# A change to a kernel

A Trainium2 kernel in Tile. Each change is traced through the code before it is run; then its result is given, and at the end why.

## The inputs

From the reference program:

~~~python
D_MODEL = 1024
BATCH = 1
SEQ = 512
DEPTH = 1
HG_HEADS = 8
HG_DK = 128
HG_DV = D_MODEL // HG_HEADS
HG_CHUNK = 32
NSA_HEADS = 8
NSA_GROUPS = 2
NSA_REP = NSA_HEADS // NSA_GROUPS
NSA_DK = 128
NSA_DV = 128
CMP_BLOCK = 32
CMP_STRIDE = 16
CMP_HIDDEN = 128
SLC_BLOCK = 64
SLC_TOPK = 16
WINDOW = 512
Q_BLOCK = 64
FORCE_SCORE = 1e4
REL_BUCKETS = 32
REL_MAX_DIST = 128
N_GROUPS = 4
EXP_PER_GROUP = 8
N_EXPERTS = N_GROUPS * EXP_PER_GROUP
TOPK_IN_GROUP = 2
D_EXPERT = D_MODEL // 2
MOE_BLOCK = 128
ALPHA = (2 * DEPTH) ** 0.25
BETA = (8 * DEPTH) ** -0.25
SPLITS = (HG_HEADS * HG_DK, HG_HEADS * HG_DK, HG_HEADS * HG_DV, HG_HEADS * HG_DV,
          NSA_HEADS * NSA_DK,
          NSA_GROUPS * NSA_DK, NSA_GROUPS * NSA_DV,
          NSA_GROUPS * NSA_DK, NSA_GROUPS * NSA_DV,
          NSA_GROUPS * NSA_DK, NSA_GROUPS * NSA_DV,
          3 * NSA_HEADS, D_MODEL, D_MODEL)
D_IN = sum(SPLITS)
CHUNK = 64
N_MIXERS = 4
N_HEADS = 16
HEAD_DIM = D_MODEL // N_HEADS
def setup_inputs(seed=0):
    out = dict(first_inputs(seed))
    for name, value in second_inputs(seed + 1).items():
        if name != "x":
            out[name + "_2"] = value
    return out
def setup_inputs(seed=0):
    import zlib
    import numpy as np
    out = dict(_drawn_inputs(seed))
    spreads = {}
    factors = {'b_in': 5.6,
     'hg_lb_logits': 4.167,
     'hg_norm_w': 4.765,
     'cmp_pos_k': 8.0,
     'cmp_w1_k': 3.786,
     'cmp_b1_k': 64.0,
     'cmp_w2_k': 4.246,
     'cmp_pos_v': 6.76,
     'cmp_b1_v': 34.875,
     'rel_bias': 3.037,
     'router_grp_b': 22.815,
     'router_exp_b': 16.789}
    for name, (base, spread) in spreads.items():
        noise = np.random.default_rng([zlib.crc32(name.encode()), seed]).standard_normal(out[name].shape)
        drawn = base * np.exp(spread * noise) if base else spread * noise
        out[name] = __import__('jax').numpy.asarray(drawn.astype(out[name].dtype))
    for name, factor in factors.items():
        out[name] = (out[name] * factor).astype(out[name].dtype)
    return out
~~~

## The kernel

This version passes the check below. Parts that the changes do not touch are left out, as marked.

~~~python
import math
from contextlib import ExitStack, contextmanager
import numpy as np
import concourse.bass as bass
import concourse.tile as tile
from concourse import mybir
from concourse.masks import make_identity
F32 = mybir.dt.float32
F32R = mybir.dt.float32r
BF = mybir.dt.bfloat16
I32 = mybir.dt.int32
U8 = mybir.dt.uint8
# ... lines 13 to 15 left out
PSUM = bass.MemoryType.PSUM
# ... lines 17 to 25 left out
    def tile(self, shape, dtype, **kw):
        size = 4 * math.prod(shape[1:])
        n = self.least or (64 if size >= 512 else None)
        return self.pool.tile(shape, dtype, align_bytes=n, **kw)
# ... lines 30 to 33 left out
def consts(g, pool, wpool):
# ... lines 35 to 37 left out
    g.ones = pool.tile([128, 128], F32, name="ones")
    nc.gpsimd.memset(g.ones, 1.0)
# ... lines 40 to 43 left out
    g.ws = WS(g, wpool, 3, 4)
class Parts:
    def __init__(self, tiles, h):
        self.tiles, self.h = tiles, h
    def __getitem__(self, ix):
        return self.tiles[ix[1] // self.h][(ix[0], ix[1] % self.h) + ix[2:]]
class WS:
# ... lines 51 to 58 left out
    def half(self, rv, a, b, pin=None):
# ... lines 60 to 63 left out
        with tc.issue_after(pin[0].ins) if pin else ExitStack():
            self.last_hi = nc.scalar.activation(hi, rv, AF.Copy)
        with tc.issue_after(pin[1].ins) if pin else ExitStack():
            self.last = nc.vector.tensor_tensor(lo, rv, hi.bitcast(F32), op=ALU.subtract)
# ... lines 68 to 74 left out
def mm3(nc, ps, terms):
    n = len(terms)
    for i, (lh, ll, rh, rl) in enumerate(terms):
        nc.tensor.matmul(ps, lh, rh, start=(i == 0), stop=False)
        nc.tensor.matmul(ps, lh, rl, start=False, stop=False)
        last = nc.tensor.matmul(ps, ll, rh, start=False, stop=(i == n - 1))
    return last
# ... lines 82 to 84 left out
        for ps, t in zip(pss, terms):
# ... lines 86 to 89 left out
def split(g, hi, lo, src, tmp=None):
    g.nc.scalar.activation(hi, src, AF.Copy)
# ... lines 92 to 102 left out
def transposed(g, pool, pp, x, dg, sc, sh, hi, lo, ptags):
    nc = g.nc
    for k0 in range(0, 8, len(ptags)):
        ps = [pp.tile([128, 4, 128], F32, name="tps", tag=t, bufs=b) for t, b in ptags[:8 - k0]]
        for i in range(4):
            for k, p in enumerate(ps):
# ... lines 109 to 149 left out
def route_state(g, pool):
    nc = g.nc
    r = g.route = G()
    r.row = pool.tile([128, 2, 4], F32, name="row")
# ... lines 154 to 157 left out
    r.at = pool.tile([128, 32], I32, name="at")
    r.obase = pool.tile([128, 1], F32, name="obase")
    r.pidx = iota(g, pool, [128, 1], [[0, 1]], "pidx", 1)
class Front:
    def __init__(self, g, pool, work, pp, ptags, x1d, cols, mods, w_rg, w_re, b_rg, b_re):
        nc = g.nc
        self.g, self.pool, self.work, self.pp, self.ptags, self.x1d = g, pool, work, pp, ptags, x1d
# ... lines 165 to 194 left out
    def sums(self):
        nc, g = self.g.nc, self.g
        for k in range(8):
            nc.tensor.matmul(self.lps[:, 4:6], g.ones, self.w_r[:, k], start=(k == 0), stop=(k == 7))
        nc.vector.tensor_copy(self.uv[:, 0], self.lps[:, 4])
        nc.vector.tensor_tensor(self.uv[:, 1], self.lps[:, 5], self.b_r, op=ALU.add)
    def logits(self, i, x):
        g, pool, pp = self.g, self.work, self.pp
# ... lines 203 to 221 left out
    def high(self, i, x, n):
# ... lines 223 to 225 left out
        nc.scalar.activation(g.nhi[:, i], n, AF.Copy)
# ... lines 227 to 233 left out
def router(g, f, pp, ptag, pbufs):
# ... lines 235 to 257 left out
    m1, _, oh1 = first_max(ing, 8, "a")
    in2 = rp.tile([128, 4, 8], F32, name="in2")
    nc.vector.scalar_tensor_tensor(in2, oh1, -3e38, ing, op0=ALU.mult, op1=ALU.add)
    m2, _, oh2 = first_max(in2, 8, "b")
    OH = rp.tile([128, 2, 4, 32], F32, name="OH")
    for j, oh in enumerate((oh1, oh2)):
# ... lines 264 to 281 left out
    nc.vector.tensor_tensor_scan(cum, g.ones[:, 0:32], nb, 0.0, op0=ALU.mult, op1=ALU.add)
# ... lines 283 to 292 left out
    nc.vector.tensor_reduce(r.row, OH, axis=AX.X, op=ALU.add)
    def rest(pool):
        x, ok, dx = (rp.tile([128, 1], F32, name=n) for n in ("swx", "swo", "swd"))
        le, at = gt[:, :, 0], gt[:, :, 1]
# ... lines 297 to 301 left out
        nc.vector.tensor_scalar(x, x, -float(SWAP), ok, op0=ALU.add, op1=ALU.mult)
        nc.vector.tensor_scalar(dx, x, -1.0, None, op0=ALU.mult)
        nc.vector.tensor_scalar(x, x, float(SWAP), None, op0=ALU.add)
        nc.vector.tensor_scalar(at, r.iot[:, 0:32], x, None, op0=ALU.is_equal)
        nc.vector.scalar_tensor_tensor(at, r.iot[:, 0:32], float(SWAP), at, op0=ALU.is_equal, op1=ALU.subtract)
# ... lines 307 to 314 left out
        for q, first in enumerate((x64, 64.0 * SWAP)):
            nc.vector.tensor_scalar(ro, r.row, first, None, op0=ALU.subtract)
# ... lines 317 to 319 left out
        nc.vector.scalar_tensor_tensor(r.row, ro, dx, r.row, op0=ALU.mult, op1=ALU.add)
        nc.vector.tensor_scalar(x64, ok, -64.0, 64.0, op0=ALU.mult, op1=ALU.add)
        nc.vector.tensor_scalar(ro, r.row, 2047.5, None, op0=ALU.is_gt)
        nc.vector.scalar_tensor_tensor(r.row, ro, x64, r.row, op0=ALU.mult, op1=ALU.add)
        nc.vector.tensor_copy(r.rowi, r.row)
# ... lines 325 to 347 left out
class Stream:
    def __init__(self, g, w1, w3, w2):
        self.g, self.w, self.raws, self.ring, self.n, self.regs = g, (w1, w3, w2), {}, [], 0, {}
# ... lines 351 to 367 left out
    def fetch(self, e, j, h):
        if (e, j, h) in self.raws:
# ... lines 370 to 372 left out
        sync, ws = self.g.nc.sync, self.g.ws
        kind, n = self.place()
        if kind == "parts":
            t = [ws.pool.tile([128, 1024], F32, tag=x, name=x + "raw", bufs=ws.nhi) for x in ("whi", "wlo")]
            for q in range(2):
                self.last = sync.dma_start(t[q], v[:, 1024 * q:1024 * q + 1024])
        else:
            u = (ws.raw(1, 2048)[:, 0] if kind == "raw" else
                 kind.tile([128, 2048], F32, tag="xraw", name="xraw", bufs=n))
            self.last = sync.dma_start(u, v)
            t = [u[:, 0:1024], u[:, 1024:2048]]
        self.raws[e, j, h] = t
UP = ((0, 0), (1, 0), (0, 1), (1, 1))
def t2_early(g, pool, w1, w3, w2):
    st = g.stream = Stream(g, w1, w3, w2)
    st.add(pool, 5)
    st.add("raw", g.ws.nraw)
# ... lines 390 to 392 left out
def t2_ahead(g):
    st = g.stream
    for n in LATE:
        st.add(g.es2.enter_context(sbuf(g.tc, name="t2late%d" % n, bufs=1, side="right", reuse_waits="tile")), n)
    st.add("parts", g.ws.nhi)
# ... lines 398 to 400 left out
def t2(g, yscr, x1d, g2, ln2g_, ln2b_, ahead):
    nc, tc, ws, r, st = g.nc, g.tc, g.ws, g.route, g.stream
    alloc, raws = st.alloc, st.raws
    es = g.es2
    with es:
        pp = es.enter_context(tc.tile_pool(name="t2p", bufs=1, space=PSUM))
        ee = es.enter_context(ExitStack())
        eg = ee.enter_context(sbuf(tc, name="t2g", bufs=1, side="right"))
        def gather(nblk, base, between=None):
            n = nblk * 64
            rb = eg.tile([128, 2, 4], F32, name="rb", tag="rb", bufs=2)
            if isinstance(base, int):
                nc.vector.tensor_scalar(rb, r.row, float(-base), None, op0=ALU.add)
            else:
                nc.vector.tensor_scalar(rb, r.row, base, None, op0=ALU.subtract)
            oh = eg.tile([128, 4, n], F32R, name="oh", tag="oh%d" % nblk, bufs=1)
            for i in range(4):
                o1 = eg.tile([128, 256], F32, name="o1", tag="o1", bufs=1)[:, :n]
                nc.vector.tensor_scalar(o1, r.iot[:, :n], rb[:, 0, i:i + 1], None, op0=ALU.is_equal)
                last = nc.vector.scalar_tensor_tensor(oh[:, i], r.iot[:, :n], rb[:, 1, i:i + 1], o1,
                                                      op0=ALU.is_equal, op1=ALU.add)
            if between is not None:
                with tc.issue_after(last.ins):
                    between()
            xg = eg.tile([128, 8 * nblk, 64], F32, name="xg", tag="xg%d" % nblk, bufs=2 if nblk > 1 else 1)
            def step(s):
# ... lines 427 to 434 left out
                for k in range(8 // nblk):
                    dst, src = xg[:, 8 * s + k * nblk:8 * s + k * nblk + nblk], ps[:, k * nblk:k * nblk + nblk]
                    sc, sh = (g.cols2[:, q, 8 // nblk * s + k:8 // nblk * s + k + 1] for q in range(2))
                    if k % 2:
                        nc.vector.tensor_scalar(dst, src, sc, sh, op0=ALU.mult, op1=ALU.add)
                    else:
                        nc.scalar.activation(dst, src, AF.Identity, scale=sc, bias=sh)
            return xg.rearrange("p (k b) n -> p k b n", b=nblk), step
        def up(xs, raw, together=True):
            pss = [pp.tile([128, 512], F32, name="A", tag="A", bufs=3) for _ in xs]
# ... lines 445 to 466 left out
        def down(sgs, raw, stores):
            yps = [pp.tile([128, 512], F32, name="yp", tag="yp", bufs=2) for _ in sgs]
# ... lines 469 to 476 left out
            for yp, store in zip(yps, stores):
# ... lines 478 to 481 left out
                else:
                    for nh in range(2):
                        p = slice(64 * nh, 64 * nh + 64)
# ... lines 485 to 498 left out
        def store_at(row):
            if row == 29 * 64:
                return y29.append
            if 1920 <= row < 2048:
                return ylast[row - 1920:row - 1856]
            return lambda y: nc.gpsimd.dma_start(yscr[row:row + 64].rearrange("r (h n) -> h r n", h=2), y)
        xgs, y29 = {}, []
        def raw(e):
            def get(j, h):
                st.fetch(e, j, h)
                return raws.pop((e, j, h))
# ... lines 510 to 522 left out
        def onehot_last():
            rb = eg.tile([128, 2, 4], F32, name="rb", tag="rb", bufs=2)
            nc.vector.tensor_scalar(rb, r.row, -30.0 * 64, None, op0=ALU.add)
            oh = eg.tile([128, 4, 128], F32, name="ohl", tag="oh4", bufs=1)
            for i in range(4):
                o1 = eg.tile([128, 256], F32, name="o1", tag="o1", bufs=1)[:, 0:128]
                for j, t in enumerate((o1, oh[:, i])):
# ... lines 530 to 539 left out
        def late():
            xa, yy, last = [], [], []
            DG = alloc()[:, 0:1024].rearrange("p (i n) -> p i n", n=128)
# ... lines 543 to 545 left out
            def go(f, **kw):
                with tc.issue_after(last[-1].ins) if last else ExitStack():
                    last.append(f(**kw))
            for i in range(4):
# ... lines 550 to 558 left out
                if i == 1:
                    lnt = alloc()
                    for q, v in enumerate((ln2g_, ln2b_)):
                        go(nc.gpsimd.dma_start, out=lnt[:, 1024 * q:1024 * q + 1024], in_=AP(v, 0, [[0, 128], [1, 1024]]))
            return lnt[:, 0:1024], lnt[:, 1024:2048], xa, yy, last[-1], DG
# ... lines 564 to 597 left out
        for e in range(32):
            ts = up(sources(e + 1), raw(e + 1)) if e < 31 else None
            if e == 30:
                for h in range(2):
                    st.fetch(e, 2, h)
                with tc.issue_after(st.last.ins):
                    late_store = nc.sync.dma_start(yscr[1856:1920].rearrange("r (h n) -> h r n", h=2), y29[0])
                with tc.issue_after(late_store.ins):
# ... lines 606 to 610 left out
            if e == 29:
                oht, ylast = onehot_last()
            if e == 30:
                ln2g, ln2b, xa, yys, last, DG = late()
        with tc.issue_after(g.pins[0][0].ins):
            nc.scalar.preload_act_table_set("sqrt_and_others")
        ee.close()
        x2 = Parts([g.x_tile(F32) for _ in range(4)], 1)
        with sbuf(tc, name="t2f", bufs=1) as fp:
            g.dg2 = []
            for i in range(4):
                a = xa[i]
                tot = fp.tile([128, 2], F32, name="tot", tag="tot", bufs=4)
                for nh in range(2):
                    s = slice(512 * nh, 512 * nh + 512)
                    ps = pp.tile([128, 512], F32, name="cps", tag="A", bufs=3)
                    nc.tensor.matmul(ps, oht[:, i], ylast[:, s], start=True, stop=False)
                    for j in range(2):
                        nc.tensor.matmul(ps, DG[:, 2 * i + j], yys[i][:, j, s], start=False, stop=(j == 1))
                    nc.vector.scalar_tensor_tensor(a[:, s], a[:, s], 2.0 ** 0.25, ps, op0=ALU.mult, op1=ALU.add,
                                                   accum_out=tot[:, nh:nh + 1])
                layer_norm(g, fp, a, tot, ln2g, ln2b, x2[:, i], "l2")
                g.dg2.append(rms_diag(g, fp, x2[:, i], i, g.xpool, ("ljunk2", 1)))
                g.pins.append((g.last_sqrt, g.last_dg))
            with tc.issue_after(last.ins):
                ahead()
    return x2
HQ, HF, HI, HGT, NQ = 0, 1024, 2048, 3072, 4096
KC, VC, KS, VS, KW, VW, NG, MGH, MGN = 5120, 5376, 5632, 5888, 6144, 6400, 6656, 6680, 7704
def per_partition(g, cp, lp, pp, lists, name):
    nc = g.nc
    rows = sum(it[3] for it in lists)
    pt = cp.tile([128, rows], F32, name=name)
    t = lp.tile([128, 128], F32, name="ptr" + name)
    out, r = {}, 0
    for eng, src, off, cnt, names in lists:
        eng.dma_start(t[r:r + cnt], AP(src, off, [[128, cnt], [1, 128]]))
        for n, k in names:
            out[n] = pt[:, r:r + k]
            r += k
    ps = pp.tile([128, 512], F32, name="ptp", tag="pj", bufs=3)
    nc.tensor.transpose(ps[:, :rows], t[:rows], g.ident[:rows, :rows])
    nc.scalar.activation(pt, ps[:, :rows], AF.Copy)
    return out
class Ada:
    def __init__(self, g, pool, pp, ptag="pj", pbufs=3):
        self.g, self.pool, self.pp, self.ptag, self.pbufs = g, pool, pp, ptag, pbufs
        self.queue, self.rows, self.raw = [], 2, None
    def act(self, c, name):
        nc = self.g.nc
        t = self.g.cp.tile([128, 8], F32, name=name)
        nc.sync.dma_start(t, c.rearrange("o (p k) -> p (o k)", p=128))
        s = self.g.cp.tile([128, 8], F32, name=name + "s")
        nc.scalar.activation(s, t, AF.Silu)
        return s
    def acc(self, w, s, v, h, rows=None, raw=None):
        nc = self.g.nc
        rows, raw = rows or self.rows, raw or self.raw
        a = self.pool.tile([128, 512], F32, name="acc", tag="acc", bufs=1)
        wv = w.rearrange("(p k) n -> p k n", p=128)
        c0 = v * 1024 + h * 512
        for k0 in range(0, 8, rows):
            r = raw() if raw else self.pool.tile([128, rows, 512], F32, name="araw", tag="araw", bufs=2)
            nc.sync.dma_start(r, wv[:, k0:k0 + rows, c0:c0 + 512])
            for k in range(k0, k0 + rows):
                if k == 0:
                    nc.vector.tensor_scalar(a, r[:, k - k0], s[:, 0:1], None, op0=ALU.mult)
                else:
                    nc.vector.scalar_tensor_tensor(a, r[:, k - k0], s[:, k:k + 1], a, op0=ALU.mult, op1=ALU.add)
                if k % 2 or self.raw:
                    yield
        return a
    def col(self, w, s, v, h, b, dst, gain=None, **kw):
        nc = self.g.nc
        a = yield from self.acc(w, s, v, h, **kw)
        ps = self.pp.tile([128, 512], F32, name="adp", tag=self.ptag, bufs=self.pbufs)
        for j in range(4):
            nc.tensor.matmul(ps[:, j:j + 1], a[:, j * 128:(j + 1) * 128], self.g.ones[:, 0:1], start=True, stop=True)
        nc.vector.tensor_tensor(dst, ps[:, 0:4], b, op=ALU.add)
        if gain is not None:
# ... lines 691 to 712 stand in the diff
        br = self.pool.tile([1, 512], F32, name="br", tag="br", bufs=1)
        nc.gpsimd.dma_start(br, AP(b, v * 1024 + h * 512, [[512, 1], [1, 512]]))
        if mul is not None:
            mr = self.pool.tile([1, 512], F32, name="mr", tag="mr", bufs=1)
            nc.gpsimd.dma_start(mr, mul[0:1, h * 512:h * 512 + 512])
        a = yield from self.acc(w, s, v, h)
        ps = self.pp.tile([128, 512], F32, name="adr", tag=self.ptag, bufs=self.pbufs)
        nc.tensor.matmul(ps[0:1], self.g.ones[:, 0:1], a, start=True, stop=True)
        nc.vector.scalar_tensor_tensor(br, ps[0:1], add, br, op0=ALU.add, op1=ALU.add)
        if mul is not None:
            nc.vector.tensor_tensor(br, br, mr, op=ALU.mult)
        nc.gpsimd.dma_start(dst[0:1, h * 512:h * 512 + 512], br)
        yield
    def pump(self, n=1):
        while n and self.queue:
            try:
                next(self.queue[0])
                n -= 1
            except StopIteration:
                self.queue.pop(0)
def ada_first(ada, d, m, ca):
    q = []
    for n, v, add in (("g1", 2, 1.0), ("sc2", 4, 1.0), ("sh2", 3, 0.0), ("g2", 5, 1.0)):
        q += [ada.row(d.ada_w[0], ca, v, h, d.ada_b[0], getattr(m, n), add) for h in range(2)]
    return q
def ada_second(ada, d, m, vec, ca2, names):
    q = []
    for n in names:
        for h in range(2):
            c = slice(4 * h, 4 * h + 4)
            if n in ("gm", "gf"):
                v, k = {"gm": (2, 1), "gf": (5, 3)}[n]
                q.append(ada.row(d.ada_w_2[0], ca2, v, h, d.ada_b_2[0], getattr(m, n), 0.0, d.norm_g_2[0, k:k + 1]))
            else:
                v, b, gain = {"Am": (1, "scm", "ng0"), "Bm": (0, "shm", None), "Af": (4, "scf", "ng2"),
                              "Bf": (3, "shf", None)}[n]
                q.append(ada.col(d.ada_w_2[0], ca2, v, h, vec[b][:, c], getattr(m, n)[:, c],
                                 gain=vec[gain][:, c] if gain else None))
    return q
def t1(g, d):
    nc, tc = g.nc, g.tc
    top = ExitStack()
    with top:
        pp = top.enter_context(tc.tile_pool(name="t1p", bufs=1, space=PSUM))
        b_in = d.b_in[0]
        eh, ek, ea = (top.enter_context(ExitStack()) for _ in range(3))
        hp = eh.enter_context(sbuf(tc, 256, name="t1h", bufs=1))
        hhi = hp.tile([128, 8, 512], F32R, name="hhi")
        hlo = hp.tile([128, 8, 512], F32R, name="hlo")
        op_ = eh.enter_context(sbuf(tc, name="t1o", bufs=1))
        adp = ea.enter_context(sbuf(tc, name="t1ada", bufs=1, side="right"))
        ada = Ada(g, adp, pp)
        ca, ca2 = ada.act(d.c, "ca"), ada.act(d.c_2, "ca2")
        ex = top.enter_context(ExitStack())
        xp = ex.enter_context(sbuf(tc, name="t1x", bufs=1))
        xs = []
        for i in range(4):
            x = xp.tile([128, 1024], F32, name="x%d" % i)
            nc.sync.dma_start(x, d.x[0, 128 * i:128 * i + 128])
            xs.append(x)
        vec = per_partition(g, g.cp, xp, pp, [
            (nc.sync, d.ada_b[0], 0, 16, (("sh1", 8), ("sc1", 8))),
            (nc.sync, b_in, 0, 52, (("hq", 8), ("hf", 8), ("", 8), ("hg", 8), ("nq", 8), ("kc", 2), ("vc", 2),
                                      ("ks", 2), ("", 2), ("kw", 2), ("", 2))),
            (nc.sync, d.hg_lb_logits[0], 0, 16, (("lb0", 8), ("lb1", 8))),
            (nc.sync, d.hg_norm_w[0], 0, 8, (("nw", 8),)),
            (nc.sync, d.cmp_b1_k[0], 0, 1, (("b1k", 1),)), (nc.sync, d.cmp_b1_v[0], 0, 1, (("b1v", 1),))], "pt1")
        ws = g.ws
# ... lines 781 to 788 stand in the diff
                    raws.append(r)
            if h == 0:
                first = ws.load(8, 256, w_in[:, :, HF:HF + 256])
        m = g.mod
        S1 = xp.tile([128, 8], F32, name="S1")
        H1 = xp.tile([128, 8], F32, name="H1")
        def scaled(h):
            for k in range(4 * h, 4 * h + 4):
                t = xp.tile([128, 512], F32, name="htmp", tag="htmp", bufs=2)
                if k < 4 or k % 2:
                    nc.scalar.activation(t, hf[k], AF.Identity, scale=S1[:, k:k + 1], bias=H1[:, k:k + 1])
                    split(g, hhi[:, k], hlo[:, k], t)
                else:
                    nc.vector.tensor_scalar(t, hf[k], S1[:, k:k + 1], H1[:, k:k + 1], op0=ALU.mult, op1=ALU.add)
                    split(g, hhi[:, k], hlo[:, k], t)
        for i in range(4):
            mv = layer_norm_stats(g, xp, xs[i], "l0")
            nc.scalar.activation(xs[i], xs[i], AF.Identity, scale=mv[:, 1:2], bias=mv[:, 2:3])
        hf = {}
        for k in (4, 5, 6, 7, 0, 1, 2, 3):
            tag, n = ("pj", 3) if k > 3 else (("b0", "hU")[k // 2], 2)
            ps = pp.tile([128, 4, 128], F32, name="tps", tag=tag, bufs=n)
            for i in range(4):
                nc.tensor.transpose(ps[:, i], xs[i][:, k * 128:(k + 1) * 128], g.ident)
            hf[k] = ps.rearrange("p a b -> p (a b)")
            if k > 3:
                t = op_.tile([128, 512], F32, name="xnT", tag="o", bufs=8)
                nc.scalar.activation(t, hf[k], AF.Copy)
# ... lines 817 to 830 stand in the diff
            (nc.gpsimd, d.ada_b_2[0], 0, 48, (("shm", 8), ("scm", 8), ("", 8), ("shf", 8), ("scf", 8), ("", 8))),
            (nc.gpsimd, d.norm_g_2[0, 0], 0, 8, (("ng0", 8),)), (nc.gpsimd, d.norm_g_2[0, 2], 0, 8, (("ng2", 8),))],
            "pt2"))
        oh = xp.tile([33, 1024], F32, name="boh")
        nc.gpsimd.dma_start(oh, d.onehot)
        rel = xp.tile([33, 8], F32, name="rel")
        nc.gpsimd.memset(rel[32:33], 1e30)
        nc.gpsimd.dma_start(rel[0:32], d.rel_bias.rearrange("h b -> b h"))
        nc.vector.tensor_scalar(rel[0:32], rel[0:32], -1.0, None, op0=ALU.mult)
        vb = xp.tile([8, 1024], F32, name="vb")
        for h2 in range(2):
            ps = pp.tile([128, 512], F32, name="vbp", tag="b0", bufs=2)
            nc.tensor.matmul(ps[0:8], rel, oh[:, 512 * h2:512 * h2 + 512], start=True, stop=True)
            nc.scalar.activation(vb[:, 512 * h2:512 * h2 + 512], ps[0:8], AF.Copy)
        nc.gpsimd.dma_start(g.vbias, vb)
        ex.close()
        lb = g.cp.tile([128, 8], F32, name="lb")
        om = g.cp.tile([128, 8], F32, name="om")
        mx = g.cp.tile([128, 3, 8], F32, name="lbt")
        with tc.issue_after(ada.last.ins):
            nc.vector.tensor_tensor(mx[:, 0], vec["lb0"], vec["lb1"], op=ALU.max)
        nc.vector.tensor_tensor(mx[:, 1], vec["lb0"], mx[:, 0], op=ALU.subtract)
        nc.vector.tensor_tensor(mx[:, 2], vec["lb1"], mx[:, 0], op=ALU.subtract)
        nc.scalar.activation(mx[:, 1:3], mx[:, 1:3], AF.Exp)
        nc.vector.tensor_tensor(mx[:, 0], mx[:, 1], mx[:, 2], op=ALU.add)
        nc.vector.reciprocal(mx[:, 0], mx[:, 0])
        nc.vector.tensor_tensor(lb, mx[:, 1], mx[:, 0], op=ALU.mult)
        nc.vector.tensor_scalar(om, lb, -1.0, 1.0, op0=ALU.mult, op1=ALU.add)
        ada.queue = ada_first(ada, d, m, ca) + ada_second(ada, d, m, vec, ca2, ("Am", "Bm"))
        calls = [0]
        def pump():
            calls[0] += 1
            if calls[0] > 8:
                ada.pump(1 + (calls[0] % 3 == 0))
        def feat(whi, wlo, f):
            pump()
            ps = pp.tile([128, 512], F32, tag="pj", name="pj", bufs=3)
            s = slice(f * 128, f * 128 + 128)
            mm3(nc, ps, [(whi[:, k, s], wlo[:, k, s], hhi[:, k], hlo[:, k]) for k in range(8)])
            return ps
        def tok(whi, wlo, i, n, ps):
            if i % 2:
                pump()
            s = slice(i * 128, i * 128 + 128)
            mm3(nc, ps, [(hhi[:, k, s], hlo[:, k, s], whi[:, k], wlo[:, k]) for k in range(8)])
        kp = ek.enter_context(sbuf(tc, 32, name="t1k", bufs=1, side="right"))
        kT, vv, outs = {}, {}, ([], [])
        flag = kp.tile([128, 1], F32, name="flag")
        for nm in ("ks", "kw"):
            kT[nm] = kp.tile([128, 2, 512], F32, name=nm)
        for nm in ("vs", "vw"):
            vv[nm] = kp.tile([128, 4, 256], F32, name=nm)
        gates = kp.tile([128, 4, 24], F32, name="gates")
        kcmp = kp.tile([128, 2, 31], F32, name="kcmp")
        vcmp = kp.tile([31, 2, 128], F32, name="vcmp")
        nc.gpsimd.memset(flag, 1.0)
        nc.gpsimd.affine_select(out=flag, in_=flag, pattern=[[0, 1]], compare_op=ALU.is_ge, fill=0.0, base=-31,
                                channel_multiplier=1)
        bv = kp.tile([128, 2, 280], F32, name="bv")
        nc.gpsimd.dma_start(bv[:, 0, 0:256], AP(b_in, VS, [[0, 128], [1, 256]]))
        nc.gpsimd.dma_start(bv[:, 1], AP(b_in, VW, [[0, 128], [1, 280]]))
        def side_proj(q):
            if q < 2:
                nm, col = (("ks", KS), ("kw", KW))[q]
                w = ws.get(8, 256, w_in[:, :, col:col + 256])
                for f in range(2):
                    nc.scalar.activation(kT[nm][:, f], feat(*w, f), AF.Identity, bias=vec[nm][:, f:f + 1])
            else:
                nm, col = (("vs", VS), ("vw", VW))[q - 2]
                w = ws.get(8, 256, w_in[:, :, col:col + 256])
                for i2 in range(2):
                    ps = pp.tile([128, 2, 256], F32, tag="pj", name="pj", bufs=3)
                    for j in range(2):
                        tok(*w, 2 * i2 + j, 256, ps[:, j])
                    nc.vector.tensor_tensor(vv[nm][:, 2 * i2:2 * i2 + 2], ps,
                                            bv[:, q - 2:q - 1, 0:256].to_broadcast([128, 2, 256]), op=ALU.add)
        with sbuf(tc, 32, name="t1g", bufs=1) as gp:
            mask = gp.tile([128, 128], I32, name="hmask")
            nc.gpsimd.memset(mask, 1)
            nc.gpsimd.affine_select(out=mask, in_=mask, pattern=[[1, 128]], compare_op=ALU.is_ge, fill=0, base=0,
# ... lines 911 to 924 left out
            for pr in range(4):
# ... lines 926 to 928 left out
                if pr:
                    fw = ws.get(8, 256, w_in[:, :, HF + 256 * pr:HF + 256 * pr + 256])
                else:
                    pss = [pp.tile([128, 512], F32, tag="pj", name="pj", bufs=3) for _ in range(2)]
                    mm3_by_k(nc, pss, [[(first[0][:, k, s], first[1][:, k, s], hhi[:, k], hlo[:, k]) for k in range(8)]
                                       for s in (slice(0, 128), slice(128, 256))])
                for f in range(2):
# ... lines 936 to 939 left out
                    nc.scalar.activation(ft[:, 0:512], ps, AF.Sigmoid, bias=vec["hf"][:, h:h + 1])
# ... lines 941 to 970 left out
                qw = ws.get(8, 256, w_in[:, :, HQ + 256 * pr:HQ + 256 * pr + 256])
                qs = []
                for f in range(2):
                    ps = feat(*qw, f)
                    qin = gp.tile([128, 512], F32, name="qin", tag="qin", bufs=2)
                    nc.vector.scalar_tensor_tensor(qin, ps, vec["hq"][:, 2 * pr + f:2 * pr + f + 1], fs[f][0],
# ... lines 977 to 981 left out
                wh, wl = ws.get(8, 256, w_in[:, :, HI + 256 * pr:HI + 256 * pr + 256])
                v = gp.tile([128, 4, 256], F32, name="v", tag="v", bufs=2)
                for i2 in range(2):
                    ps = pp.tile([128, 2, 256], F32, tag="pj", name="pj", bufs=3)
# ... lines 986 to 989 left out
                gw = ws.get(8, 256, w_in[:, :, HGT + 256 * pr:HGT + 256 * pr + 256])
                gs = []
                for f in range(2):
                    ps = feat(*gw, f)
                    sg = gp.tile([128, 512], F32, name="sg", tag="sg", bufs=2)
                    nc.scalar.activation(sg, ps, AF.Sigmoid, bias=vec["hg"][:, 2 * pr + f:2 * pr + f + 1])
                    gs.append(sg)
                side_proj(pr)
                for f in range(2):
# ... lines 999 to 1005 left out
                    nc.scalar.activation(ku, kt, AF.Copy)
# ... lines 1007 to 1019 left out
                    o = pp.tile([128, 4, 128], F32, name="ho", tag="ho", bufs=1)
# ... lines 1021 to 1025 left out
                        S2 = gp.tile([128, 128], F32, name="S", tag="S", bufs=3)
# ... lines 1027 to 1034 left out
                    on = gp.tile([128, 4, 128], F32, name="on", tag="on", bufs=1)
# ... lines 1036 to 1040 left out
                    for tt in range(4):
                        nc.scalar.activation(on[:, tt], o[:, tt], AF.Copy, scale=ss[:, tt:tt + 1])
                        nc.tensor.transpose(oT[:, tt], on[:, tt], g.ident)
                    ob = op_.tile([128, 512], F32, name="o", tag="o", bufs=8)
                    nc.vector.scalar_tensor_tensor(ob, oT.rearrange("p a b -> p (a b)"), vec["nw"][:, h:h + 1], sg,
                                                   op0=ALU.mult, op1=ALU.mult)
                    outs[0].append(ob)
        with sbuf(tc, name="t1c", bufs=1) as cpo:
# ... lines 1049 to 1051 left out
            for nm, col, w1, w2, pos, b1 in cmps:
                kt = cpo.tile([128, 2, 512], F32, name=nm)
                kw_ = ws.get(8, 256, w_in[:, :, col:col + 256])
                for f in range(2):
                    nc.scalar.activation(kt[:, f], feat(*kw_, f), AF.Identity, bias=vec[nm][:, f:f + 1])
# ... lines 1057 to 1068 left out
            wg = ws.load(8, 24, w_in[:, :, NG:NG + 24])
            wgs = cpo.tile([128, 8, 48], F32R, name="wgs")
            nc.scalar.activation(wgs[:, :, 0:24], wg, AF.Copy)
# ... lines 1072 to 1074 left out
            gps = pp.tile([128, 512], F32, tag="pj", name="pj", bufs=3)
# ... lines 1076 to 1080 left out
            nc.scalar.activation(gsb, gps[0:48], AF.Copy)
            ps = pp.tile([128, 4, 24], F32, tag="pj", name="pj", bufs=3)
# ... lines 1083 to 1087 left out
            for br, (nm, col, w1, w2, pos, b1) in enumerate(cmps):
# ... lines 1089 to 1103 left out
                nc.scalar.activation(h1, hps[:, 0:62], AF.Silu, bias=vec[b1])
# ... lines 1105 to 1114 left out
        with sbuf(tc, name="t1q", bufs=1) as qp:
# ... lines 1116 to 1121 left out
            def evac(dst, src):
                ev[0] += 1
                if ev[0] % 2:
                    nc.vector.tensor_copy(dst, src)
                else:
                    nc.scalar.activation(dst, src, AF.Copy)
            for pr in range(4):
                qw = ws.get(8, 256, w_in[:, :, NQ + 256 * pr:NQ + 256 * pr + 256])
                qT = qp.tile([128, 2, 512], F32, name="qT", tag="qT", bufs=2)
                for f in range(2):
                    nc.vector.tensor_scalar(qT[:, f], feat(*qw, f), vec["nq"][:, 2 * pr + f:2 * pr + f + 1],
                                            -(128.0 ** -0.5), op0=ALU.add, op1=ALU.mult)
                for f in range(2):
# ... lines 1135 to 1137 left out
                    with tc.issue_after(nc.gpsimd.dma_start(W, AP(g.vbias, 1024 * h, [[1, 128], [1, 897]])).ins):
# ... lines 1139 to 1162 left out
                    o = pp.tile([128, 512], F32, name="no", tag="ho", bufs=1)
                    nc.tensor.matmul(o, vcmp[:, gg], pct, start=True, stop=False)
                    last = ("kw", 3)
                    for br, (kn, vn) in enumerate((("ks", "vs"), ("kw", "vw"))):
                        for i in range(4):
                            n = 128 * (i + 1)
                            S = pp.tile([128, 512], F32, name="S", tag="hU", bufs=2)
# ... lines 1170 to 1186 left out
                            for j in range(i + 1):
                                nc.tensor.matmul(o[:, 128 * i:128 * i + 128], vv[vn][:, j, 128 * gg:128 * gg + 128],
                                                 PT[:, j], start=False, stop=((kn, i) == last and j == i))
                    ob = np_.tile([128, 512], F32, name="n", tag="n", bufs=8)
                    nc.scalar.activation(ob, o, AF.Copy)
                    outs[1].append(ob)
        ada.pump(-1)
# ... lines 1194 to 1201 left out
        with sbuf(tc, name="t1mm", bufs=1) as tp_:
            ada.pool, ada.rows, ada.raw = tp_, 4, lambda: ws.raw(4, 512)
            ada.queue = ada_second(ada, d, m, vec, ca2, ("gm", "Af", "Bf", "gf"))
            hi2 = tp_.tile([128, 2, 8, 512], F32R, name="hi2")
            lo2 = ([], [])
            for q, (p, tag) in enumerate(((op_, "o"), (np_, "n"))):
# ... lines 1208 to 1215 left out
            for c in range(4):
                ts = []
                for q, (col, nm, wb) in enumerate(((MGH, "mgh", wbh), (MGN, "mgn", wbn))):
                    w = ws.get(8, 256, w_in[:, :, col + 256 * c:col + 256 * c + 256])
                    sgs = []
                    for f in range(2):
                        sg = tp_.tile([128, 512], F32, name="msg", tag="msg%d" % f, bufs=2)
                        nc.scalar.activation(sg, feat(*w, f), AF.Sigmoid,
                                             bias=vec[nm][:, 2 * c + f:2 * c + f + 1])
                        sgs.append(sg)
                    wh, wl = ws.get(8, 256, wb[:, :, 256 * c:256 * c + 256])
                    for f in range(2):
                        ps = pp.tile([128, 512], F32, tag="pj", name="pj", bufs=3)
                        s = slice(f * 128, f * 128 + 128)
                        mm3(nc, ps, [(wh[:, k, s], wl[:, k, s], hi2[:, q, k], lo2[q][k]) for k in range(8)])
                        ada.pump(4)
# ... lines 1232 to 1236 left out
            ada.pump(-1)
        eh.close()
        finish_t1(g, d, pp, mhi, mlo, em)
def finish_t1(g, d, pp, mhi, mlo, em):
    nc, tc, ws, m = g.nc, g.tc, g.ws, g.mod
    g.xpool = g.xo_.enter_context(sbuf(tc, name="x2p", bufs=1))
    g.xt = {F32: [], F32R: []}
    def x_tile(dtype):
        first = dtype == F32R and not g.xt[dtype]
        pool, kw = (early, {}) if first else (g.xpool, {"tag": "xt", "bufs": 4})
# ... lines 1247 to 1249 left out
    x1 = Parts([x_tile(F32) for _ in range(4)], 1)
# ... lines 1251 to 1253 left out
    raw = [ws.load(8, 256, wo[:, :, 256 * c:256 * c + 256]) for c in range(3)]
    w = [ws.split(raw[c], 8, 256) for c in range(2)]
# ... lines 1256 to 1259 left out
    xp = eq.enter_context(sbuf(tc, name="x1q", bufs=1))
    def bcast(src, name):
        t = xp.tile([128, 1024], F32, name=name)
# ... lines 1263 to 1265 left out
    raw.append(ws.load(8, 256, wo[:, :, 768:1024]))
    g.cols2 = early.tile([128, 2, 8], F32, name="cols")
    f = Front(g, xk, xp, pp, ("ho", 1, "b0", 2), g.x1d, g.cols2, (m.sc2, m.sh2),
# ... lines 1269 to 1272 left out
    tot = xp.tile([128, 4, 5], F32, name="tot")
    tot2 = xp.tile([128, 4], F32, name="tot2")
    xss = []
    def product(i, c):
        s, cs, xi = slice(128 * i, 128 * i + 128), slice(256 * c, 256 * c + 256), x1[:, i]
        ps = pp.tile([128, 256], F32, tag="pj", name="pj", bufs=3)
        hi, lo = w[c]
        last = mm3(nc, ps, [(mhi[:, k, s], mlo[:, k, s], hi[:, k], lo[:, k]) for k in range(8)])
        y = ps
        if c < 2:
            y = xp.tile([128, 256], F32, name="yo", tag="yo", bufs=1)
# ... lines 1284 to 1290 left out
        if c == 3:
            xs = xp.tile([128, 1024], F32, name="ax", tag="ax", bufs=2)
            layer_norm(g, xp, xi, t[:, 3:5], l1g, l1b, xs, "l1", tot2[:, i:i + 1])
            xss.append(xs)
        return last
    for c in range(2):
# ... lines 1297 to 1300 left out
        w.append(ws.split(raw[2 + c], 8, 256))
# ... lines 1302 to 1312 left out
    for i, c in ((0, 2), (1, 2), (0, 3), (1, 3), (2, 2), (2, 3), (3, 2), (3, 3)):
        mm = product(i, c)
        if (i, c) == (1, 2):
            with tc.issue_after(mm.ins):
                f.sums()
        for what, q in order.get((i, c), ()):
            what(q)
    for q in (2, 3):
        with tc.issue_after(f.last_sqrt.ins):
# ... lines 1322 to 1327 left out
def qkv_raw(ws, n, v, queue):
    grp, m = n // 3, n % 3
    raw = ws.raw(8, 256)
# ... lines 1331 to 1338 left out
def t3_ahead(g, w_qkv):
    return [qkv_raw(g.ws, n, w_qkv.rearrange("(k p) n -> p k n", p=128), g.nc.gpsimd) for n in range(3)]
def t3(g, x2, raws, w_qkv, w_o, w_in, w_out, out):
    nc, tc, ws, mod = g.nc, g.tc, g.ws, g.mod
    es = ExitStack()
    with es:
        pp = es.enter_context(tc.tile_pool(name="t3p", bufs=1, space=PSUM))
        ptags = (("z", 3), ("z", 3), ("tr", 1), ("pv", 1), ("z", 3), ("pj", 3))
# ... lines 1347 to 1359 left out
        with es2:
# ... lines 1361 to 1370 left out
            with tc.issue_after(g.last_sqrt.ins):
                pre = nc.scalar.preload_act_table_set("natural_log_exp_and_others")
            ks = [ap.tile([128, 4, 512], F32R, name="k%d" % j) for j in range(2)]
            for k in ks:
                for b in range(2):
                    other = slice(64 - 64 * b, 128 - 64 * b)
                    nc.vector.tensor_scalar(k[other, 2 + b], one0[other], 0.0, None, op0=ALU.mult)
            def weights(n):
                p = g.pins
                return (ws.split(raws[n], 8, 256, (p[4], p[4]) if n else (p[2], p[3])) if n < 3 else
                        ws.split(qkv_raw(ws, n, qkv_v, nc.gpsimd if n < 6 else nc.sync), 8, 256))
            def proj_qk(n):
                whi, wlo = weights(n)
                pss = [pp.tile([128, 512], F32, tag="pj", name="pj", bufs=3) for _ in range(2)]
                terms = [[(whi[:, k, s], wlo[:, k, s], hhi[:, k], hlo[:, k]) for k in range(8)]
                         for s in (slice(0, 128), slice(128, 256))]
# ... lines 1387 to 1393 left out
                for b in range(2):
                    own, other = (slice(64 * x, 64 * x + 64) for x in (b, 1 - b))
                    nc.scalar.activation(q[own, b], pss[0][own], AF.Copy, scale=0.125)
                    nc.vector.scalar_tensor_tensor(q[other, b], pss[0][own], 0.125, q[own, b].bitcast(F32),
                                                   op0=ALU.mult, op1=ALU.subtract)
                for b in range(2):
                    own, other = (slice(64 * x, 64 * x + 64) for x in (b, 1 - b))
                    nc.scalar.activation(k[own, b], pss[1][own], AF.Copy)
                    if b:
                        nc.vector.tensor_copy(k[other, b], pss[1][own])
                    else:
                        nc.scalar.activation(k[other, b], pss[1][own], AF.Copy)
                    nc.vector.tensor_tensor(k[own, 2 + b], pss[1][own], k[own, b].bitcast(F32), op=ALU.subtract)
                return q, k
            def proj_v(n):
                whi, wlo = weights(n)
                v = ap.tile([128, 4, 256], F32, name="v", bufs=2)
                for i2 in range(2):
                    ps = pp.tile([128, 2, 256], F32, tag="pj", name="pj", bufs=3)
                    for j in range(2):
                        s = slice((2 * i2 + j) * 128, (2 * i2 + j) * 128 + 128)
                        mm3(nc, ps[:, j], [(hhi[:, k, s], hlo[:, k, s], whi[:, k], wlo[:, k]) for k in range(8)])
                    nc.scalar.activation(v[:, 2 * i2:2 * i2 + 2], ps, AF.Copy)
                return v
            ev = [0]
            def attn(grp, f, q, k, v):
                at = [ap.tile([128, 10, 128], F32, name="aT", tag="aT", bufs=4) for _ in range(2)]
                for i, hs in ((0, (0, 1)), (1, (0, 1)), (2, (0,)), (3, (0,)), (3, (1,)), (2, (1,))):
# ... lines 1422 to 1426 left out
                    s = slice(128 * i, 128 * i + 128)
                    for b, r in enumerate(hs):
# ... lines 1429 to 1439 left out
                    for b in range(nb):
                        c = slice(b * n, b * n + n)
# ... lines 1442 to 1447 left out
                    for b, r in enumerate(hs):
# ... lines 1449 to 1453 left out
                        dst = at[r][:, b0:b0 + i + 1]
                        if ev[0] % 2:
                            nc.vector.tensor_copy(dst, tp[:, 0:i + 1])
                        else:
                            nc.scalar.activation(dst, tp[:, 0:i + 1], AF.Copy)
# ... lines 1459 to 1472 left out
        if True:
            def out_stage(bp, wfetch, terms, nk, gv, rsname, dst_fn):
# ... lines 1475 to 1478 left out
                for nh in range(2):
                    c = slice(nh * 512, nh * 512 + 512)
                    ps = [pp.tile([128, 512], F32, tag=t, name="pj", bufs=b) for t, b in (("pj", 3), ("pj", 3), ("pj", 3), ("z", 3))]
# ... lines 1482 to 1517 left out
            out_stage(bp, lambda k, kn, nh: ws.get(kn, 512, wo_v[:, k:k + kn, nh * 512:nh * 512 + 512]),
                      lambda k, i: (ohi[:, k, 128 * i:128 * i + 128], olo[:, k, 128 * i:128 * i + 128]),
                      8, mod.gm, "rs1", lambda i: dg.append(rms_diag(g, cp, x2[:, i], i)))
            transposed(g, cp, pp, x2, dg, mod.Af, mod.Bf, hhi, hlo, ptags[:5] + (("pj", 3),))
# ... lines 1522 to 1527 left out
            for c in range(11):
                gh, gl = ws.get(8, 256, wi_v[:, :, c * 256:c * 256 + 256])
                uh, ul = ws.get(8, 256, wi_v[:, :, 2816 + c * 256:2816 + c * 256 + 256])
                for f in range(2):
                    s = slice(f * 128, f * 128 + 128)
                    pg, pu = [pp.tile([128, 512], F32, tag=t, name="pj", bufs=b) for t, b in (("pj", 3), ("z", 3))]
# ... lines 1534 to 1548 left out
            out_stage(bp, lambda k, kn, nh: ws.get(kn, 512, wf_v[:, k:k + kn, nh * 512:nh * 512 + 512]),
# ... lines 1550 to 1566 left out
def program(tc, d, out):
# ... lines 1568 to 1570 left out
    with sbuf(tc, 32, name="c", bufs=1) as cp, sbuf(tc, 256, name="w", bufs=1, side="right", reuse_waits="tile") as wp, \
# ... lines 1572 to 1580 left out
        for j, n in enumerate(("g1", "sc2", "sh2", "g2", "gm", "gf")):
# ... lines 1582 to 1585 left out
        raws = []
        x2 = t2(g, g.yscr, g.x1d, m.g2, d.ln2_g[0], d.ln2_b[0],
                lambda: raws.extend(t3_ahead(g, d.sb_w_qkv_2[0])))
        t3(g, x2, raws, d.sb_w_qkv_2[0], d.sb_w_o_2[0], d.ffn_w_in_2[0], d.ffn_w_out_2[0], out[0])
# ... lines 1590 to 1604 left out
~~~

## The check

Each version is built for the chip and then run in the instruction-level simulator with its race detector on. The run must end, and the outputs must be finite and agree with the reference within bounds. A version can fail by a data race, a semaphore race, a deadlock, NaN or inf, wrong values, a read of memory that it has not written, or a refusal by the build. The simulator fills memory that was never written with NaN and refuses most reads of bytes that still belong to an earlier tile. Tile gives a tile its slot at its first write; tiles of one tag take their slots in the order in which the code first writes them, while other ready work may be reordered; a deadlock over slots is found when the kernel is built. The race detector takes semaphore waits and drains, with what follows from them, as order. Queue order serves between TensorE's matmuls and transposes, except in the row-tile case below; on another engine it does not order a compute instruction's write after an earlier compute instruction's read, whatever the distance. It also counts as data races, when nothing orders them, two engines on one PSUM bank and 32-partition quadrant, reads included; two matmuls from different row tiles of one tiling mode into one bank and quadrant; and two Pool instructions in which different Q7 cores both read or both write the same 16 partitions, the cores being counted from each operand's start partition. A wait on an engine's compute instruction covers its earlier compute instructions. Most reads of SBUF or PSUM bytes last written under another tensor's name are refused, padding included.

## Change 1, to the kernel above

~~~diff
--- before.py
+++ after.py
@@ -691,22 +691,22 @@
             nc.vector.scalar_tensor_tensor(dst, dst, 1.0, gain, op0=ALU.add, op1=ALU.mult)
         yield
     def first(self, pool, s, parts):
-        nc = self.g.nc
-        ps = self.pp.tile([128, 512], F32, name="adp", tag="ho", bufs=1)
-        for v, (raws, b, dst, add) in enumerate(parts):
-            a = pool.tile([128, 512], F32, name="sacc", tag="sacc", bufs=2)
-            for k in range(8):
-                r, c = raws[k // 4][:, k % 4], s[:, k:k + 1]
-                if k == 0:
-                    nc.vector.tensor_scalar(a, r, c, None, op0=ALU.mult)
-                else:
-                    nc.vector.scalar_tensor_tensor(a, r, c, a, op0=ALU.mult, op1=ALU.add)
+        nc, ones = self.g.nc, self.g.ones
+        ps = self.pp.tile([128, 512], F32, name="adf", tag="ho", bufs=1)
+        for k in range(8):
+            for v, (raws, b, dst, add) in enumerate(parts):
+                nc.tensor.matmul(ps[64 * v:64 * v + 1], s[:, k:k + 1], raws[k // 4][:, k % 4], start=(k == 0), stop=(k == 7))
+        row = pool.tile([128, 512], F32, name="sacc", tag="sacc", bufs=2)
+        pc = [self.pp.tile([128, 512], F32, name="adp", tag="pj", bufs=3) for _ in range(2)]
+        for v in range(2):
+            p = slice(64 * v, 64 * v + 1)
+            nc.scalar.activation(row[p], ps[p], AF.Copy)
             for j in range(4):
-                nc.tensor.matmul(ps[:, 4 * v + j:4 * v + j + 1], a[:, j * 128:(j + 1) * 128], self.g.ones[:, 0:1],
+                nc.tensor.matmul(pc[v][:, j:j + 1], row[p, j * 128:(j + 1) * 128], ones[p, 0:1],
                                  start=True, stop=True)
         def last():
             for v, (raws, b, dst, add) in enumerate(parts):
-                self.last = nc.vector.scalar_tensor_tensor(dst, ps[:, 4 * v:4 * v + 4], add, b, op0=ALU.add, op1=ALU.add)
+                self.last = nc.vector.scalar_tensor_tensor(dst, pc[v][:, 0:4], add, b, op0=ALU.add, op1=ALU.add)
         return last
     def row(self, w, s, v, h, b, dst, add, mul=None):
         nc = self.g.nc
@@ -781,8 +781,8 @@
         w_in = d.w_in[0].rearrange("(k p) n -> p k n", p=128)
         w_ada, raws = d.ada_w[0].rearrange("(p k) n -> p k n", p=128), []
         for h in range(2):
-            for v in (0, 1):
-                for k in range(2):
+            for k in range(2):
+                for v in (0, 1):
                     r = (ws.raw(4, 512) if len(raws) < 3 else
                          xp.tile([128, 4, 512], F32, name="xraw", tag="xraw", bufs=5))
                     nc.sync.dma_start(r, w_ada[:, 4 * k:4 * k + 4, v * 1024 + h * 512:v * 1024 + h * 512 + 512])
@@ -817,14 +817,12 @@
                 hf[k] = t
         def sums(h):
             c = slice(4 * h, 4 * h + 4)
-            return ada.first(xp, ca, [(raws[4 * h + 2 * v:4 * h + 2 * v + 2], vec[n][:, c], dst[:, c], float(v))
+            return ada.first(xp, ca, [(raws[4 * h + v:4 * h + v + 3:2], vec[n][:, c], dst[:, c], float(v))
                                       for v, (n, dst) in enumerate((("sh1", H1), ("sc1", S1)))])
-        last = [sums(0), sums(1)]
         first = ws.split(first, 8, 256)
-        with tc.issue_after(ws.last.ins):
-            last[0]()
+        sums(0)()
         scaled(0)
-        last[1]()
+        sums(1)()
         scaled(1)
         vec.update(per_partition(g, g.cp, xp, pp, [
             (nc.gpsimd, b_in, MGH, 16, (("mgh", 8), ("mgn", 8))),
~~~

### Trace

1. Hunks.
- Hunk 1, `Ada.first`: the VectorE accumulation into `sacc` becomes 16 matmuls into `ps` ("adf", tag "ho", bufs 1) at partitions 0 and 64. One `row` tile (tag "sacc"), two ScalarE copies, two `pc` tiles ("adp", tag "pj", bufs 3), eight K=1 matmuls. `last()` reads `pc[v][:, 0:4]`.
- Hunk 2: the load loops swap, k outside, v inside; the order of `raws` changes.
- Hunk 3: the slice becomes `raws[4h+v : 4h+v+3 : 2]`; `last[...]` and the `issue_after(ws.last.ins)` block go; `sums(h)()` runs directly before `scaled(h)`.

2. Do the indices match the new load order? The index is now 4h + 2k + v.
- h=0, v=0: `raws[0:3:2]` = 0, 2. h=0, v=1: `raws[1:4:2]` = 1, 3.
- h=1, v=0: `raws[4:7:2]` = 4, 6. h=1, v=1: `raws[5:8:2]` = 5, 7.
Each pair is (k=0, k=1) of one v. `raws[k // 4][:, k % 4]` is then row k of `w_ada`: k=0 is tile 0 row 0, k=5 tile 1 row 1, k=7 tile 1 row 3. The first three loads still go to `ws.raw`, the other five fill `xraw` with bufs 5.

3. Values. `s = ca` is [128, 8] from `"o (p k) -> p (o k)"`, the weight is `"(p k) n -> p k n"`, so both index row 8p+k. `matmul(ps[64v], s[:, k:k+1], raw)` has K=128, M=1, N=512 and gives the sum over p; eight trips add over k. The old code summed over k first and over p second; the total is the same. The second stage has `row[p, j*128:(j+1)*128]` as lhsT (K=1, M=128) and `ones[p, 0:1]` as rhs (N=1), so `pc[v][m, j] = row[j*128+m]`, the layout the old `ps[:, 4v+j]` had. `add` and `b` are unchanged. All operands are F32, as in `Ada.row`'s M=1, N=512 matmul, so no narrower precision enters.

4. Two groups are open at once in the "ho" bank: does `start=True` of v=1 clear the bits of v=0? Issue runs (k0,v0,start), (k0,v1,start), (k1,v0), ... (k7,v1,stop). Partition 0 is quadrant 0, partition 64 quadrant 2. The Trainium skill, "PSUM — Partial Sum Buffer", states that a first matmul clears bits only over the bank and the quadrants it writes, and that groups in different quadrants of one bank are independent. Each group begins with its own `start=(k == 0)`, also on h=1 when the bank is reused. Both operands start at partition 0 with K=128, so both groups are one row tile and two column tiles (0 and 64), which the same page allows in one bank. 512 fp32 fill the bank exactly.

5. Are unwritten bytes read? `activation(row[p], ps[p])` reads partitions 0 and 64 only, both written in step 4. The K=1 matmuls read `row[p, 0:512]`, written under the name `sacc` by that copy; partitions 1 to 63 and 65 to 127 stay unread. `ones[64:65, 0:1]` is covered by the memset of the whole tile. `last()` reads columns 0 to 3 of `pc[v]`, written for j = 0..3 on 128 partitions.

6. Do different row tiles meet in one bank? For v=0 the operands start at partition 0, for v=1 at partition 64: two row tiles, which queue order does not separate. They write `pc[0]` and `pc[1]`, two tiles live together, hence two banks. Across h: `pc[0]` of h=1 may take a slot that `pc[1]` of h=0 held (row tile 0 after row tile 64). That write waits for the release of the old tile, which follows the VectorE read in `last()`, and that read waited on the matmul semaphores. The chain is semaphore order. Later "pj" users ("ptp", `pss`) inherit the slot the same way. lhsT and rhs share their start partition, 0 or 64, both legal tile positions by the Trainium skill, "TensorE: Matmul & The Clock Gate"; the output starts at partition 0.

7. Engines on the banks. `ps`: TensorE writes, ScalarE reads; both are one tile, where Tile serializes a same-bank pair, and the copies come after all 16 matmuls in code. Both copies are ScalarE, so no second reader exists. The h=1 `ps` waits on release after those copies. `pc[v]`: TensorE, then VectorE alone, with one PSUM input and `b` in SBUF. `row`: the v=1 copy writes partition 64 while v=0 matmuls read partition 0, disjoint bytes.

8. Can the "pj" slots deadlock? First writes in code order: ptp (pt1), tps k=4,5,6,7, pc0, pc1 (h=0), pc0, pc1 (h=1), ptp (pt2).
- ptp is released only by its copy to `pt`.
- tps k>3 are copied to `xnT` and `hf[k] = t`, so they free without S1; four `xnT` tiles fit tag "o" with bufs 8.
- `pc` of h=0 free after `last()`, which needs `vec` only.
- `pc` of h=1 need at most those releases.
At most two tiles must be held together out of three slots. tps k=0..3 sit in "b0" and "hU" until `scaled(0)`, which needs S1 and H1 columns 0 to 3; those depend on "ho" and "pj" only. Bank count is unchanged: pj 3, b0 2, hU 2, ho 1.

9. The raw slots and the moved `ws.split(first, 8, 256)`. `raws[0..2]` come from `ws.raw`, and `ws.load` for `first` follows at h=0. If `first` needs a slot of those three, it frees when the `sums(0)` matmuls have read it. The split now stands before `sums(0)` in code. Does that close a cycle? The matmuls need only `ca`, the raws and the "ho" slot, none of which depend on the split; the scheduler runs ready work ahead of the split. The DMA for `first` precedes the h=1 loads in code, and the h=0 matmuls do not need those. With `WS(g, wpool, 3, 4)` the 4 may be the raw count, leaving a free slot; the deciding lines of `WS` are left out.

10. Removed block. `issue_after(ws.last.ins)` was an ordering edge without data; `last()` keeps its dependencies on `pc`, `b` and `dst`. `scaled(h)` reads S1 and H1 after the write by tracked dependency. `ada.last` is still set, by `sums(1)()`, before its use. SBUF use of `sacc` stays two slots of 2 KiB.

11. Weighing. Indices, values, PSUM bits and slots trace clean. The riskiest new access is the K=1 matmul from row tile 64 next to the one from row tile 0; `pc = [self.pp.tile(...) for _ in range(2)]` closes it by giving each its own bank. Smaller risks remain in the unseen `WS` lines and in the builder's handling of K=1 and column-tiled fp32 matmuls. The version is expected to pass.

Verdict before the run: it passes the check (chance of passing: 77 in 100).

### Result

The version passed the check. It also gave the right result on a Trainium2 chip.

## Why change 1 passed

A near version failed with a data race:

~~~text
PsumBankConflict: PSUM bank conflict (core 0): PE WRITE(adp_265) and the earlier PE WRITE(adp_265) both use PSUM bank 1, partitions 0-31, and nothing orders them: the earlier instruction is PE instruction #53 and engine PE is only synchronized with PE instructions through #49. PSUM collision: two Tensor Engine matmuls from different row tiles (stationary operands at SBUF partitions 0 and 64, tiling mode 32x128) write the same PSUM bank quadrant (partitions 0-127 and 0-127) without ordering. The PE array runs different row tiles of one tiling mode concurrently; on trn2 this is NRT error 1004 (PSUM_COLLISION) at 4 or more fp32 columns per matmul and silently wrong sums at 1-2 columns.
[cut]
~~~

From that version to this one:

~~~diff
--- before.py
+++ after.py
@@ -698,14 +698,14 @@
                 nc.tensor.matmul(ps[64 * v:64 * v + 1], s[:, k:k + 1], raws[k // 4][:, k % 4], start=(k == 0), stop=(k == 7))
         row = pool.tile([128, 512], F32, name="sacc", tag="sacc", bufs=2)
-        pc = self.pp.tile([128, 512], F32, name="adp", tag="pj", bufs=3)
+        pc = [self.pp.tile([128, 512], F32, name="adp", tag="pj", bufs=3) for _ in range(2)]
         for v in range(2):
             p = slice(64 * v, 64 * v + 1)
             nc.scalar.activation(row[p], ps[p], AF.Copy)
             for j in range(4):
-                nc.tensor.matmul(pc[:, 4 * v + j:4 * v + j + 1], row[p, j * 128:(j + 1) * 128], ones[p, 0:1],
+                nc.tensor.matmul(pc[v][:, j:j + 1], row[p, j * 128:(j + 1) * 128], ones[p, 0:1],
                                  start=True, stop=True)
         def last():
             for v, (raws, b, dst, add) in enumerate(parts):
-                self.last = nc.vector.scalar_tensor_tensor(dst, pc[:, 4 * v:4 * v + 4], add, b, op0=ALU.add, op1=ALU.add)
+                self.last = nc.vector.scalar_tensor_tensor(dst, pc[v][:, 0:4], add, b, op0=ALU.add, op1=ALU.add)
         return last
     def row(self, w, s, v, h, b, dst, add, mul=None):
~~~

The weakest place was the second stage of `Ada.first`. Its matmuls take `row[p, j * 128:(j + 1) * 128]` as the stationary operand, with `p = slice(64 * v, 64 * v + 1)`, so v=0 runs in the row tile at SBUF partition 0 and v=1 in the one at partition 64. Both write 128 PSUM partitions.

The deciding rule comes from the Trainium skill, "PSUM — Partial Sum Buffer", and the message states it too: different row tiles of one tiling mode run concurrently and must not write one bank and quadrant unordered. Queue order does not separate them.

The near version had one `pc` tile and wrote `pc[:, 4 * v + j:4 * v + j + 1]`, columns 0 to 3 and 4 to 7 of one bank. The message names two PE writes to `adp_265` in bank 1, with stationary operands at partitions 0 and 64. These are a v=0 and a v=1 matmul of that loop: both write one `adp` tile, and of the printed matmuls into an `adp` tile only the v=1 ones take their stationary operand from partition 64. Each writes one column, where the message reports silently wrong sums on trn2; that version on a chip is not run.

The line `pc = [self.pp.tile(...) for _ in range(2)]` gives each row tile its own tile. Each stays live until `last()` reads it. While both are live they hold different "pj" banks, and a write into a reused slot waits for the release that follows that read.

The trace in hindsight. Step 6 decided it: it found the two row tiles, at partitions 0 and 64, and closed the risk with the two `pc` tiles, the fault the near version shows. Step 9 rested on the left-out `WS` lines and guessed at the 4 in `WS(g, wpool, 3, 4)`; the build shows no slot cycle, but the meaning of the 4 stays open. Step 8's bank count rested on the printed tags of "t1p" only. The build and the chip run settle step 11's doubts on K=1 and column-tiled fp32 matmuls, and support step 4 on two groups in quadrants 0 and 2 of one bank.

To carry over. When a change adds small-K matmuls of one tiling mode whose operands start at different SBUF partitions (here 0 and 64) and whose outputs share a PSUM quadrant, check that each row tile writes its own PSUM bank (here its own tile), or that a wait or an explicit drain separates them. Disjoint columns of one bank and TensorE queue order are not enough.
